# A change to a kernel

A Trainium2 kernel in raw Bass. Each change is traced through the code before it is run; then its result is given, and at the end why.

## The inputs

From the reference program:

~~~python
D_MODEL = 1024
BATCH = 1
SEQ = 1024
DEPTH = 1
CHUNK = 64
Q_BLOCK = 128
FOX_HEAD_DIM = 64
FOX_WIDTH = D_MODEL // 2
FOX_HEADS = FOX_WIDTH // FOX_HEAD_DIM
MLSTM_HEAD_DIM = 128
MLSTM_WIDTH = D_MODEL - FOX_WIDTH
MLSTM_HEADS = MLSTM_WIDTH // MLSTM_HEAD_DIM
MIX_WIDTH = FOX_WIDTH + MLSTM_WIDTH
CONV_WIDTH = 4
D_FF = 2816
N_MOD = 9
EPS = 1e-6
IN_SIZES = (FOX_WIDTH, FOX_WIDTH, FOX_WIDTH, FOX_HEADS,
            MLSTM_WIDTH, MLSTM_WIDTH, MLSTM_WIDTH, MLSTM_WIDTH, MLSTM_HEADS, MLSTM_HEADS)
IN_COLS = sum(IN_SIZES)
kernel_name = 'hymba_fox_mlstm_macaron_adaln'
_drawn_inputs = setup_inputs
def setup_inputs(seed: int = 0) -> dict:
    key = jax.random.key(seed)
    ks = jax.random.split(key, 20)
    f32 = jnp.float32
    def dense(k, shape, fan_in):
        return jax.random.normal(k, shape, f32) * fan_in ** -0.5
    def small(k, shape, s=0.02):
        return jax.random.normal(k, shape, f32) * s
    L = DEPTH
    return {
        'x': jax.random.normal(ks[0], (BATCH, SEQ, D_MODEL), f32),
        'c': jax.random.normal(ks[1], (BATCH, D_MODEL), f32),
        'w_ada': dense(ks[2], (L, D_MODEL, N_MOD * D_MODEL), D_MODEL),
        'b_ada': small(ks[3], (L, N_MOD * D_MODEL)),
        'w_ffn1_in': dense(ks[4], (L, D_MODEL, 2 * D_FF), D_MODEL),
        'w_ffn1_out': dense(ks[5], (L, D_FF, D_MODEL), D_FF),
        'w_mix_in': dense(ks[6], (L, D_MODEL, IN_COLS), D_MODEL),
        'b_fox_f': jnp.linspace(1.0, 5.0, FOX_HEADS, dtype=f32)[None] + small(ks[7], (L, FOX_HEADS), 0.1),
        'b_m_i': small(ks[8], (L, MLSTM_HEADS), 0.1),
        'b_m_f': jnp.linspace(3.0, 6.0, MLSTM_HEADS, dtype=f32)[None] + small(ks[9], (L, MLSTM_HEADS), 0.1),
        'w_conv': dense(ks[10], (L, CONV_WIDTH, 2 * MLSTM_WIDTH), CONV_WIDTH),
        'b_conv': small(ks[11], (L, 2 * MLSTM_WIDTH)),
        'g_mhn': 1.0 + small(ks[12], (L, MLSTM_WIDTH)),
        'w_mix_out': dense(ks[13], (L, MIX_WIDTH, D_MODEL), MIX_WIDTH),
        'w_ffn2_in': dense(ks[14], (L, D_MODEL, 2 * D_FF), D_MODEL),
        'w_ffn2_out': dense(ks[15], (L, D_FF, D_MODEL), D_FF),
        'g_final': 1.0 + small(ks[16], (D_MODEL,)),
    }
def setup_inputs(seed=0):
    import zlib
    import numpy as np
    out = dict(_drawn_inputs(seed))
    spreads = {}
    factors = {'b_m_i': 64.0, 'b_conv': 8.0, 'g_mhn': 24.86, 'g_final': 2.836}
    for name, (base, spread) in spreads.items():
        noise = np.random.default_rng([zlib.crc32(name.encode()), seed]).standard_normal(out[name].shape)
        drawn = base * np.exp(spread * noise) if base else spread * noise
        out[name] = jnp.asarray(drawn.astype(out[name].dtype))
    for name, factor in factors.items():
        out[name] = (out[name] * factor).astype(out[name].dtype)
    return out
~~~

## The kernel

This version passes the check below. Parts that the changes do not touch are left out, as marked.

~~~python
from contextlib import ExitStack
import concourse.bass as bass
from concourse import mybir
F32 = mybir.dt.float32
F32R = mybir.dt.float32r
BF16 = mybir.dt.bfloat16
ALU = mybir.AluOpType
ACT = mybir.ActivationFunctionType
AX = mybir.AxisListType
P = 128
BANK = 512
EPS = 1e-6
NEG = -1e30
class Core:
    X, H_HI, H_LO = 0, 32, 64
# ... lines 16 to 25 left out
    def __init__(self, nc, ctx, x):
# ... lines 27 to 31 left out
        self.ident = self.sb("ident", [P, P])
# ... lines 33 to 38 left out
        self.bank = ctx.enter_context(nc.psum_tensor("bank", [P, 8, BANK], F32))
# ... lines 40 to 55 left out
class Norm:
    def __init__(self, core, tag, shift, scale1, junk, xn, first_bank, places=None, dve_tiles=(5, 7),
# ... lines 58 to 72 left out
        self.lo_done = s(f"{tag}_lo_done")
# ... lines 74 to 110 left out
    def turn(self, pe, t):
# ... lines 112 to 114 left out
        if t >= 2:
            pe.wait_ge(self.lo_done, 2 * (t - 2) + 2)
        for half in range(2):
            for k in range(4):
                mm = pe.transpose(c.bank[:, self.bank_of(t) + half, k * P:(k + 1) * P],
                                  self.xn[t][:, (4 * half + k) * P:(4 * half + k + 1) * P], c.ident[:, :])
# ... lines 121 to 129 left out
    def keep_lo(self, dve, t):
        for half in range(2):
            dve.wait_ge(self.hi_done, 2 * t + half + 1)
            dve.tensor_tensor(self._h(self.c.h_lo, t, half), self._turned(t, half),
                              self._h(self.c.h_hi, t, half).bitcast(F32),
                              ALU.subtract).then_inc(self.lo_done, 1)
# ... lines 136 to 146 left out
    def halve_dve(self, dve, t, hv, stored):
        for half in range(2):
            turned = self._turned(t, half)
            dve.wait_ge(self.hi_done, 4 * t + 2 * half + 2 if t < 4 else 2 * t + half + 9)
            if t < 4 or half:
                dve.tensor_tensor(self._h(self.c.h_lo, t, half), turned, self._h(self.c.h_hi, t, half).bitcast(F32),
                                  ALU.subtract).then_inc(self.lo_done, 1)
# ... lines 154 to 165 left out
    def turn_halved(self, pe, t, hv):
# ... lines 167 to 169 left out
        for half in range(2):
            if 2 <= t < 6:
                pe.wait_ge(self.lo_done, 2 * (t - 2) + half + 1)
            elif t >= 6:
                pe.wait_ge(hv.made[("t1", "t3")[half]], t - 5)
            for k in range(4):
                mm = pe.transpose(c.bank[:, self.bank_of(t) + half, k * P:(k + 1) * P],
                                  self.xn[t][:, (4 * half + k) * P:(4 * half + k + 1) * P], c.ident[:, :])
            mm.then_inc(self.turned, 1)
class HalvedInput:
    OF = {"p1": "b11", "p2": "b21", "p3": "b22", "p6": "t2", "p7": "t3", "p5": "t1", "p4": "t4"}
# ... lines 181 to 190 left out
    def start(self, tag, by_tile):
        s = self.c.sem
        cut = ("t1", "t2", "t3", "t4") if by_tile else self.OPS + ("b12",)
# ... lines 194 to 196 left out
        self.lo_done = {op: s(f"{tag}_{op}_lo_done") for op in cut}
# ... lines 198 to 218 left out
        h = self.c.h_lo
        return {"b11": h[:, k, 0:BANK], "b21": h[:, 4 + k, 0:BANK], "t3": h[:, k, BANK:2 * BANK],
                "b22": h[:, 4 + k, BANK:2 * BANK], "t1": self.t1_lo[:, k, :], "t2": self.t2_lo[:, k, :],
                "t4": self.t4_lo[:, k, :]}[op]
    def cut_hi(self, act, op, ready=None):
        for k in range(4):
            if op in self.made:
                self.wait_made(act, op, k)
            if ready is not None:
                act.wait_ge(ready, k + 1)
            act.copy(self.hi(op, k), self.source(op, k)).then_inc(self.hi_done[op], 1)
    def cut_lo(self, eng, op, after=None, ks=range(4)):
        for k in ks:
            eng.wait_ge(self.hi_done[op], k + 1)
            if after is not None:
                self.wait_made(eng, after, k)
            eng.tensor_tensor(self.lo(op, k), self.source(op, k), self.hi(op, k).bitcast(F32),
                              ALU.subtract).then_inc(self.lo_done[op], 1)
    def cut_plain_lo(self, dve, op, k):
        dve.wait_ge(self.hi_done[op], k + 1)
        dve.tensor_tensor(self.plain_lo(op, k), self.source(op, k), self.hi(op, k).bitcast(F32), ALU.subtract)\
            .then_inc(self.plain_lo_done[op], 1)
    def make_t1(self, dve, ready=None, ks=range(4)):
        for k in ks:
            if ready is not None:
                dve.wait_ge(ready, k + 1)
            dve.wait_ge(self.lo_done["b11"], k + 1)
            dve.tensor_tensor(self.source("t1", k), self.source("b12", k), self.source("b11", k),
                              ALU.subtract).then_inc(self.made["t1"], 1)
    def make_t2(self, dve, ready=None, ks=range(4)):
        for k in ks:
            if ready is not None:
                dve.wait_ge(ready, k + 1)
            dve.wait_ge(self.made["t1"], k + 1)
            dve.tensor_tensor(self.source("t2", k), self.source("b22", k), self.source("t1", k),
                              ALU.subtract).then_inc(self.made["t2"], 1)
    def make_t3(self, pool, ready=None):
        for k in range(4):
            if ready is not None:
                pool.wait_ge(ready, k + 1)
            pool.wait_ge(self.made["t1"], k + 1)
            pool.tensor_tensor(self.source("t3", k), self.source("b22", k), self.source("b12", k),
                               ALU.subtract).then_inc(self.made["t3"], 1)
    def make_t4(self, dve):
        for k in range(4):
            self.wait_made(dve, "t2", k)
            if not self.by_tile:
                dve.wait_ge(self.lo_done["b21"], k + 1)
            dve.tensor_tensor(self.source("t4", k), self.source("b21", k), self.source("t2", k),
                              ALU.subtract).then_inc(self.made["t4"], 1)
# ... lines 269 to 275 stand in the diff
        self.skip = 1 if plain else 0
        if plain:
            self.extra = [core.at(f"{tag}_in_extra{i}", [P, BANK], core.G + 4 + 2 * i, F32R) for i in range(2)]
        self.steps = w_in.shape[2] // (4 * P)
        self.src = w_in.rearrange("a (k p) (g f b n) -> (a p) k g f b n", p=P, g=2, f=2, n=P)
        self.loaded = [core.kept_sem(f"{tag}_in_loaded{j}") for j in range(2)]
        self.summed = core.kept_sem(f"{tag}_in_summed")
        self.hi_done, self.lo_done = core.kept_sem(f"{tag}_in_hi_done"), core.kept_sem(f"{tag}_in_lo_done")
    def order(self, b):
        return self.LATER if b else self.first
    def before(self, b):
        return 0 if b == 0 else self.N * (b - self.skip) + 8 * self.skip
    def after(self, b, p, g):
        return self.before(b) + 2 * self.order(b).index(p) + g + 1
    def load(self, sp, b):
        for g in range(2):
            for f in range(2):
                sp.dma_start(self.buf.raw_in[b % 2][:, g, f, :, :], self.src[:, :, g, f, b, :])\
                    .then_inc(self.loaded[b % 2], 16)
    def block(self, b, g, f, k):
        return self.buf.raw_in[b % 2][:, g, f, 4 * k:4 * k + 4, :].rearrange("p k n -> p (k n)")
    def source(self, b, m):
        if self.plain and b == 0:
            return self.block(0, m % 2, m // 2 % 2, m // 4)
        g, p = m % 2, self.order(b)[m // 2]
        return {"p1": self.block(b, g, 0, 0), "p2": self.block(b, g, 0, 1), "p6": self.block(b, g, 0, 0),
                "p7": self.block(b, g, 1, 0), "p5": self.buf.s1[:, g, :], "p3": self.block(b, g, 0, 1),
                "p4": self.block(b, g, 1, 1)}[p]
    def hi(self, q):
        i = q % self.R
        if self.plain and q == 7:
            return self.extra[0][:, :]
        return self.buf.ring_a_hi[:, i, :] if i < 3 else self.buf.ring_b[:, i - 3, 0, :]
    def lo(self, q):
        i = q % self.R
        if self.plain and q == 7:
            return self.extra[1][:, :]
        return self.buf.ring_a_lo[:, i, :] if i < 3 else self.buf.ring_b[:, i - 3, 1, :]
# ... lines 314 to 320 stand in the diff
        pool.wait_ge(self.summed, 8 * (b - self.skip) + 1 + g)
        pool.tensor_tensor(self.block(b, g, 1, 0), self.block(b, g, 0, 0), self.block(b, g, 1, 0),
                           ALU.subtract).then_inc(self.summed, 1)
    def sum13(self, pool, b):
        for g in range(2):
            self.sum1(pool, b, g)
        for g in range(2):
            self.sum3(pool, b, g)
    def sum2(self, pool, b):
        for g in range(2):
            pool.wait_ge(self.lo_done, self.before(b) + 1 + g)
            pool.wait_ge(self.summed, 8 * (b - self.skip) + 3 + g)
            pool.tensor_tensor(self.block(b, g, 0, 0), self.buf.s1[:, g, :], self.block(b, g, 0, 0),
# ... lines 334 to 340 stand in the diff
    def cut_hi(self, act, b, m, freed=None):
        q, p = self.before(b) + m, self.order(b)[m // 2]
        if m < 2:
            act.wait_ge(self.loaded[b % 2], 64 * (b // 2) + 64)
        if p in self.SUM and b >= self.skip:
            act.wait_ge(self.summed, 8 * (b - self.skip) + self.SUM[p] + m % 2)
        if q >= self.R and b >= self.skip:
            act.wait_ge(freed, q - self.R + 1)
        act.copy(self.hi(q), self.source(b, m)).then_inc(self.hi_done, 1)
    def cut_lo(self, pool, b, m):
        q = self.before(b) + m
        pool.wait_ge(self.hi_done, q + 1)
        pool.tensor_tensor(self.lo(q), self.source(b, m), self.hi(q).bitcast(F32), ALU.subtract)\
            .then_inc(self.lo_done, 1)
class FfnBuffers:
    def __init__(self, core, w_ada):
        c, KD, D = core, core.KD, core.D
        M = w_ada.shape[2] // D
        self.raw_in = [c.at(f"ffn_raw_in{j}", [P, 2, 2, KD, P], c.W_RAW[j]) for j in range(2)]
        self.ring_a_hi = c.at("ffn_ring_a_hi", [P, 3, BANK], c.RING_A, F32R)
        self.ring_a_lo = c.at("ffn_ring_a_lo", [P, 3, BANK], c.RING_A + 6, F32R)
        self.ring_b = c.at("ffn_ring_b", [P, 4, 2, BANK], c.RING_B, F32R)
        self.s1 = c.at("ffn_s1", [P, 2, BANK], c.S_TEMP)
        self.g = c.at("ffn_g", [P, 4, BANK], c.G)
        self.u = c.at("ffn_u", [P, 4, BANK], c.U)
        self.ada_ring = c.at("ada_ring", [P, 4, 2 * D], c.ADA_RING)
        self.ada_more = c.at("ada_more", [P, 2, 2 * D], c.G)
        self.lead_acc = c.at("ada_lead_acc", [P, 2 * D], c.LEAD_ACC)
        self.start_junk = c.at("start_junk", [P, D], c.START_JUNK)
        self.start_xn = c.at("start_xn", [P, 2, D], c.START_XN)
        self.rest = c.at("ada_rest", [P, 3, Start.COLS], c.ADA)
        at = [c.SMALL]
        def small(name, shape):
            kb = at[0]
            at[0] += -(-shape[1] * 4 // 32) * 32 / 1024
            return c.at(name, shape, kb)
        self.c_act = small("c_act", [P, KD])
        self.brow = small("b_ada_rows", [(M + 1) * KD, P])
        self.bcol = small("b_ada_cols", [P, M * KD])
        self.mcol = small("mod_cols", [P, M * KD])
        self.mrow = small("mod_row_tiles", [(M - 2) * KD, P])
        self.ones = small("ada_ones", [P, 1])
        self.t_low = c.at("ffn_t_low", [P, 3, BANK], c.T_LOW)
        self.t_high = c.at("ffn_t_high", [P, 8, BANK], c.T_HIGH)
        self.a_stage = c.at("ffn_a_stage", [P, 12, BANK], c.A_STAGE)
        self.w_stage = c.at("ffn_w_stage", [P, 12, BANK], c.W_STAGE)
        op = lambda n, j, i: c.at(f"ffn_{n}{j}", [P, 2, BANK], c.OPS[j] + 4 * i, F32R)
        self.a_hi, self.a_lo = [op("a_hi", j, 0) for j in range(2)], [op("a_lo", j, 1) for j in range(2)]
        self.w_hi, self.w_lo = [op("w_hi", j, 2) for j in range(2)], [op("w_lo", j, 3) for j in range(2)]
        self.tmp = c.at("ffn_tmp", [P, 2, BANK], c.TMP)
# ... lines 391 to 398 left out
class Start:
# ... lines 400 to 432 left out
    def wait_summed(self, eng, k):
        if k in self.BY_PE:
            eng.wait_ge(self.summed_by_pe, self.BY_PE.index(k) + 1)
        else:
            eng.wait_ge(self.summed, self.BY_DVE.index(k) + 1)
# ... lines 438 to 470 left out
    def pool_part(self, pool):
        c = self.c
        pool.memset(c.ident[:, :], 0.0).then_inc(self.consts, 1)
        pool.wait_ge(self.consts, 1)
        pool.affine_select(out=c.ident[:, :], in_=c.ident[:, :], compare_op=ALU.not_equal,
# ... lines 476 to 522 left out
    def turn(self, pe, t):
# ... lines 524 to 528 left out
        for half in range(2):
            for k in range(4):
                mm = pe.transpose(c.bank[:, 4 + 2 * (t % 2) + half, k * P:(k + 1) * P],
                                  self.xn[t % 2][:, (4 * half + k) * P:(4 * half + k + 1) * P], c.ident[:, :])
            mm.then_inc(self.turned, 1)
    def pe_lead(self, pe):
# ... lines 535 to 537 left out
        pe.transpose(c.bank[:, 0, 0:(self.M + 1) * KD], self.brow[:, :],
                     c.ident[0:(self.M + 1) * KD, 0:(self.M + 1) * KD]).then_inc(self.b_turned, 1)
# ... lines 540 to 643 left out
    def pe_finish(self, pe):
        pe.wait_ge(self.rest_final, 4)
        pe.transpose(self.c.bank[0:(self.M - 2) * self.c.KD, 7, 0:P], self.mcol[:, 2 * self.c.KD:], self.c.ident[:, :])\
# ... lines 647 to 650 left out
class PlainStep:
    def __init__(self, core, halved, weights, start, part):
        self.c, self.hv, self.weights, self.start, self.part = core, halved, weights, start, part
# ... lines 654 to 699 left out
        for bank, i in ((4, U2), (6, U3)):
# ... lines 701 to 747 left out
    def tensor(self, pe, p_ready):
        c, hv, w, st = self.c, self.hv, self.weights, self.start
        for half in range(2):
            for k in range(8):
                op = self.op(k, half)
                if half == 0:
# ... lines 754 to 756 left out
                    if k % 4 == 0:
                        pe.wait_ge(w.lo_done, k + 4)
                    pe.wait_ge(hv.lo_done[op], k % 4 + 1)
# ... lines 760 to 781 left out
class FfnOut:
    ORDER = ("p1", "p5", "p6", "p3", "p7", "p2", "p4")
    X = ("p1", "p6", "p7", "p4")
    FRESH = ("p1", "p5", "p2")
    A = ("a11", "s1", "s2", "s4", "s3", "a12", "a22")
    W = {"p1": "w11", "p5": "w12", "p6": "w22", "p3": "w22", "p7": "w11", "p2": "w21", "p4": "w21"}
    SUMS = ("p5", "p6", "p7", "p4")
    TARGET = {"p1": (0, 0), "p5": (1, 1), "p6": (0, 1), "p3": (0, 1), "p7": (1, 1), "p2": (0, 0), "p4": (1, 0)}
# ... lines 790 to 793 left out
    def __init__(self, core, tag, buf, w_out, spill):
# ... lines 795 to 800 left out
        self.hi_done, self.lo_done = s("out_hi_done"), s("out_lo_done")
# ... lines 802 to 806 left out
    def n_of(self, p, j):
        return self.ORDER.index(p) * self.J + j
    def load_a(self, sp, n):
        if n >= self.STAGES:
            sp.wait_ge(self.lo_done, 2 * (n - self.STAGES) + 1)
        sp.dma_start(self.buf.a_stage[:, n % self.STAGES, :], self.spill[n, :, :])\
            .then_inc(self.a_loaded[n % self.STAGES], 16)
    def load_w(self, sp, n):
        p, j = self.items[n]
        if n >= self.STAGES:
            sp.wait_ge(self.lo_done, 2 * (n - self.STAGES) + 2)
        f, d = int(self.W[p][1]) - 1, int(self.W[p][2]) - 1
        dst = self.buf.t_row(j) if p == "p1" else self.buf.w_stage[:, n % self.STAGES, :]
# ... lines 820 to 825 left out
    def w_source(self, n):
        p, j = self.items[n]
        return self.buf.t_row(j) if p in ("p1", "p5", "p6", "p4") else self.buf.w_stage[:, n % self.STAGES, :]
# ... lines 829 to 837 left out
    def sum_w(self, dve, n):
# ... lines 839 to 843 left out
        before = self.ORDER[self.ORDER.index(p) - 1] if p != "p7" else "p6"
        dve.wait_ge(self.lo_done, 2 * self.n_of(before if p != "p4" else "p7", j) + 2)
        if p == "p7":
# ... lines 847 to 849 left out
    def cut_hi(self, act, n):
# ... lines 851 to 855 left out
        if p in self.SUMS:
            act.wait_ge(self.w_summed, self.SUMS.index(p) * self.J + j + 1)
# ... lines 858 to 860 left out
    def cut_lo(self, dve, n):
        for i, (hi, lo, source) in enumerate(((self.buf.a_hi, self.buf.a_lo, self.a_source(n)),
                                              (self.buf.w_hi, self.buf.w_lo, self.w_source(n)))):
            dve.wait_ge(self.hi_done, 2 * n + 1 + i)
            dve.tensor_tensor(self.op(lo, n), source, self.op(hi, n).bitcast(F32), ALU.subtract)\
                .then_inc(self.lo_done, 1)
    def multiply(self, pe, n):
        p, j = self.items[n]
        at = self.ORDER.index(p)
        pe.wait_ge(self.lo_done, 2 * n + 2)
        for i in range(4):
            bank = (4 if p in self.X else 0) + i
            if j == 0 and p not in ("p1", "p5"):
                before = max(k for k in range(at) if (self.ORDER[k] in self.X) == (p in self.X))
                pe.wait_ge(self.evicted, 4 * before + i + 1)
# ... lines 876 to 886 left out
    def evict(self, dve, p, i):
        at, d = self.ORDER.index(p), self.TARGET[p][1]
# ... lines 889 to 896 left out
    def add(self, dve, p, i):
        at, (h, d) = self.ORDER.index(p), self.TARGET[p]
# ... lines 899 to 903 left out
    def final(self, t):
        return 4 * self.ORDER.index("p2" if t < 4 else "p4") + t % 4 + 1
def ffn(core, tag, buf, halved, weights, w_out, spill, x_dram, gate_row, next_mod=None, g_final=None, out=None,
        start_in=None, after=None, lead=None):
# ... lines 908 to 927 left out
    BANK_OF = {"p1": 0, "p2": 0, "p6": 2, "p7": 2, "p5": 4, "p3": 4, "p4": 2}
    part = lambda which, i: (buf.g, buf.u)[which][:, i, :]
    def p3_early(b):
        return b == 0 and not weights.plain and weights.first == InWeights.FIRST
    def bank_of(b, p):
        return 6 if p3_early(b) and p == "p5" else BANK_OF[p]
    place = {"a11": part(1, C11), "a22": part(1, U3), "a12": part(1, C11), "s1": part(0, U2), "s2": part(0, C11),
             "s3": part(1, U2), "s4": part(0, U3)}
    plain = PlainStep(core, halved, weights, start, part) if start else None
    place_of = lambda b, a: part(1, S1) if b < FIRST and a == "a12" else place[a]
    with nc.Block() as block:
        @block.sync
        def _(sp):
            def store(b, *operands):
                for a in operands:
                    sp.wait_ge(made[a], b + 1)
                    sp.dma_start(spill[fo_operands.index(a) * STEPS + b, :, :], place_of(b, a)).then_inc(spilled[a], 16)
# ... lines 945 to 952 left out
            for b in range(STEPS):
# ... lines 954 to 963 left out
                if b + 2 < STEPS:
                    sp.wait_ge(weights.lo_done, weights.before(b + 1))
                    weights.load(sp, b + 2)
                if rest:
                    start.load_rest(sp, b, 6)
                if start and b == start.STEPS + 1:
                    start.store_rows(sp)
                if b == LAST:
                    sp.wait_ge(weights.lo_done, weights.before(STEPS))
                    for n in range(fo.EARLY):
                        fo.load_a(sp, n)
                        if n < 3:
                            fo.load_w(sp, n)
                store(b, "a22")
                if rest:
                    start.load_rest(sp, b, 7)
                store(b, "s1", "s2", "s3")
                if b >= FIRST:
                    store(b, "a12")
                store(b, "s4")
            for a in fo_operands:
                sp.wait_ge(spilled[a], 16 * STEPS)
            sp.wait_ge(p_ready, weights.before(STEPS))
            for n in range(len(fo.items)):
                if n >= fo.EARLY:
                    fo.load_a(sp, n)
                if n >= 3:
                    fo.load_w(sp, n)
                if n == 4:
                    sp.dma_start(buf.gate[:, :], core.mod(gate_row)).then_inc(fo.gate_loaded, 16)
                if n in fo.X_AT:
                    t = fo.X_AT.index(n)
                    if lead and t == 0:
                        lead.wait_stored(sp)
                    sp.dma_start(core.xres[:, t, :], x_dram[t * P:(t + 1) * P, :])\
                        .then_inc(fo.x_loaded[t // 4], 16)
                if n == 44:
                    if next_mod is not None:
                        norm.load(sp, next_mod)
                    else:
                        sp.dma_start(buf.scale1[:, :], g_final.partition_broadcast(P)).then_inc(norm.loaded, 16)
            if next_mod is not None:
                sp.wait_ge(fo.lo_done, 2 * (len(fo.items) // fo.STAGES * fo.STAGES))
                after.load(sp)
            else:
                for t in range(NS):
                    sp.wait_ge(norm.scaled, t + 1)
                    sp.dma_start(out[0, t * P:(t + 1) * P, :], core.xres[:, t, :]).then_inc(stored, 16)
                sp.wait_ge(stored, 16 * NS)
        @block.gpsimd
        def _(pool):
            def weight_parts(b):
# ... lines 1016 to 1022 stand in the diff
                        halved.cut_lo(pool, "t3")
                    if b == FIRST and start and m == 7:
                        halved.cut_lo(pool, "b22", after="t2")
            if start:
                start.pool_part(pool)
                weights.sum13(pool, 1)
                halved.make_t3(pool, start.h_b22)
                weight_parts(1)
            else:
                lead.gpsimd(pool)
                for m in range(4, 8):
                    weights.cut_lo(pool, 0, m)
                halved.cut_lo(pool, "t3")
                for m in range(8, N):
                    weights.cut_lo(pool, 0, m)
            for b in range(FIRST + 1, STEPS):
                weights.sum13(pool, b)
                weight_parts(b)
            if next_mod is None:
                for t in range(NS):
                    norm.inverse(pool, t)
            else:
                for t in range(4):
                    norm.inverse(pool, t)
                for t in range(4, NS):
                    norm.inverse(pool, t)
        @block.scalar
        def _(act):
            def keep_s1(b, g):
                act.wait_ge(p_ready, weights.after(b, "p1", g))
                if b and g == 0:
                    act.wait_ge(made["a12"], b)
                elif b > FIRST:
                    act.wait_ge(c21_made, 2 * (b - FIRST))
                elif b:
                    act.wait_ge(spilled["a12"], 16)
                    act.wait_ge(made["s4"], 1)
                act.copy(part(g, S1), core.bank[:, g, :]).then_inc(s1_kept, 1)
            def silu11(b):
                act.wait_ge(p_ready, weights.after(b, "p2", 0))
                if b:
                    act.wait_ge(spilled["s2"], 16 * b)
                    act.wait_ge(made["s4"], b)
                act.activation(part(0, C11), core.bank[:, 0, :], ACT.Silu).then_inc(g11_done, 1)
            def silu(b, i, made):
                act.wait_ge(made, 2 * (b - FIRST) + 1)
                act.activation(part(0, i), part(0, i), ACT.Silu).then_inc(silu_done, 1)
            def next_op(b, m):
                if m < N - weights.R:
                    weights.cut_hi(act, b, m + weights.R, p_ready)
                elif b < LAST:
                    weights.cut_hi(act, b + 1, m + weights.R - N, p_ready)
            if start:
                start.act_lead(act)
                plain.scalar(act, p_ready, g11_done, lambda i: part(0, i), (C11, S1, U2, U3))
            else:
                lead.scalar(act, lambda g: keep_s1(0, g))
                halved.cut_hi(act, "t2")
            for b in range(FIRST, STEPS):
# ... lines 1082 to 1090 stand in the diff
                    if m == 13:
                        silu(b, S1, c21_made)
                    next_op(b, m)
                    if b == FIRST and m in (1, 3, 5):
                        halved.cut_hi(act, {1: "t3", 3: "t1", 5: "t4"}[m])
                    if b == LAST and m in (11, 13):
                        fo.cut_hi(act, (m - 11) // 2)
            for n in range(2, len(fo.items)):
                fo.cut_hi(act, n)
                if 70 <= n < 74:
                    act.wait_ge(fo.added, fo.final(n - 70))
                    norm.square(act, n - 70)
            if next_mod is not None:
                act.wait_ge(fo.lo_done, 2 * len(fo.items) - 1)
                after.cut_hi(act)
            for t in range(NS):
                if next_mod is not None:
                    norm.keep_hi(act, t)
                if t < 4:
                    act.wait_ge(fo.added, fo.final(t + 4))
                    norm.square(act, t + 4)
        @block.vector
        def _(dve):
            def hidden11(b):
                dve.wait_ge(p_ready, weights.after(b, "p2", 1))
                dve.wait_ge(g11_done, b + 1)
                if b:
                    dve.wait_ge(spilled["a12" if b > FIRST else "a11"], 16 * b)
                dve.tensor_tensor(part(1, C11), core.bank[:, 1, :], part(0, C11), ALU.mult).then_inc(made["a11"], 1)
            def sum_onto(b, p, g, src, dst, made):
                dve.wait_ge(p_ready, weights.after(b, p, g))
                dve.tensor_tensor(dst, core.bank[:, bank_of(b, p) + g, :], src, ALU.add).then_inc(made, 1)
            def make_u2(b, g):
                dve.wait_ge(s1_kept, 2 * (b - FIRST) + 1 + g)
                if b:
                    dve.wait_ge(spilled[("s1", "s3")[g]], 16 * b)
                    dve.wait_ge(made["s2"], b)
                sum_onto(b, "p6", g, part(g, S1), part(g, U2), u2_made)
            def make_u3(b, g):
                if b:
                    dve.wait_ge(spilled[("s4", "a22")[g]], 16 * b)
                sum_onto(b, "p7", g, part(g, S1), part(g, U3), u3_made)
            def make_c22(b, g):
                dve.wait_ge(u3_made, 2 * (b - FIRST) + 1 + g)
                sum_onto(b, "p5", g, part(g, U3), part(g, U3), c22_made)
            def make_c12(b, g):
                dve.wait_ge(u2_made, 2 * (b - FIRST) + 1 + g)
                if p3_early(b):
                    sum_onto(b, "p5", g, part(g, U2), part(g, U2), p5_added)
                    dve.wait_ge(p5_added, g + 1)
                sum_onto(b, "p3", g, part(g, U2), part(g, U2), c12_made)
            def make_c21(b, g):
# ... lines 1143 to 1145 left out
                sum_onto(b, "p4", g, part(g, S1), part(g, (S1, C11)[g]), c21_made)
# ... lines 1147 to 1150 left out
            def sums123(b):
                for op, in0, in1, how, after in (("s1", part(1, U2), part(1, U3), ALU.add, (a21_made, made["a22"])),
                                                 ("s2", place["s1"], part(1, C11), ALU.subtract, (made["s1"],)),
                                                 ("s3", part(1, C11), part(1, U2), ALU.subtract, (made["s2"],))):
                    for sem in after:
# ... lines 1156 to 1160 left out
            if start:
                start.dve_lead(dve, weights)
                plain.vector(dve)
                halved.make_t4(dve)
                plain.hidden(dve, 1, C11, part(1, C11), g11_done, 1, plain.ready, 2, made["a11"])
                plain.hidden(dve, 3, S1, part(1, S1), plain.silu_done, 1, plain.ready, 4, made["a12"])
                halved.cut_lo(dve, "t2", after="t4")
                plain.hidden(dve, 5, U2, part(1, U2), plain.silu_done, 2, p_ready, 6, a21_made)
                plain.hidden(dve, 7, U3, part(1, U3), plain.silu_done, 3, p_ready, 8, made["a22"])
                sums123(0)
                sum4(0)
            else:
                lead.vector(dve)
                halved.make_t4(dve)
                halved.cut_lo(dve, "t2", after="t4")
            for b in range(FIRST, STEPS):
# ... lines 1177 to 1187 left out
                if b == FIRST:
                    halved.cut_lo(dve, "t1", after="t2", ks=(0, 1))
                make_u2(b, 1)
                if b == FIRST:
                    halved.cut_lo(dve, "t1", after="t2", ks=(2, 3))
# ... lines 1193 to 1230 left out
            for n in range(1, len(fo.items)):
# ... lines 1232 to 1234 left out
                if at >= 1 and j in fo.EVICT_AT[at == 6]:
                    fo.evict(dve, fo.ORDER[at - 1], fo.EVICT_AT[at == 6].index(j))
                if at >= 1 and j - 1 in fo.EVICT_AT[at == 6]:
                    fo.add(dve, fo.ORDER[at - 1], fo.EVICT_AT[at == 6].index(j - 1))
# ... lines 1239 to 1243 left out
            if next_mod is not None:
                norm.scale(dve, 3)
                dve.wait_ge(fo.lo_done, 2 * len(fo.items))
                after.cut_lo(dve)
            else:
                scale_out(3)
            for t in range(NS + 2):
                if t < 4:
                    fo.evict(dve, "p4", t)
                if 1 <= t < 5:
                    fo.add(dve, "p4", t - 1)
# ... lines 1255 to 1263 left out
        def _(pe):
            def product(b, m):
                q, g, p, e = weights.before(b) + m, m % 2, weights.order(b)[m // 2], b - FIRST
                op, fresh = HalvedInput.OF[p], p in ("p1", "p6", "p5") or (p3_early(b) and p == "p3")
                dst = core.bank[:, bank_of(b, p) + g, :]
                pe.wait_ge(weights.lo_done, q + 1)
                if p == "p1" and b:
                    pe.wait_ge((g11_done, made["a11"])[g], b)
                if p == "p2":
                    pe.wait_ge(s1_kept, 2 * e + 1 + g)
                if p == "p6" and e:
                    pe.wait_ge(c21_made, 2 * e - 1 + g)
                elif p == "p6" and b:
                    pe.wait_ge((plain.silu_done, made["a12"])[g], 1)
                if p == "p7":
                    pe.wait_ge(u2_made, 2 * e + 1 + g)
                if p == "p5" and e:
                    pe.wait_ge(c12_made, 2 * e - 1 + g)
                elif p == "p5" and b:
                    pe.wait_ge((plain.silu_done, a21_made)[g], (2, 1)[g])
                if p == "p3" and not p3_early(b):
                    pe.wait_ge(c22_made, 2 * e + 1 + g)
                if p == "p4":
                    pe.wait_ge(u3_made, 2 * e + 1 + g)
                if lead and b == 0:
                    lead.before(pe, p, g)
                for k in range(4):
                    if e == 0 and g == 0 and op in halved.lo_done:
                        pe.wait_ge(halved.lo_done[op], k + 1)
# ... lines 1293 to 1298 left out
            if start:
                start.pe_lead(pe)
                plain.tensor(pe, p_ready)
# ... lines 1302 to 1316 left out
            if next_mod is not None:
                for t in range(NS):
                    norm.turn(pe, t)
                    if 2 <= t < 6:
                        pe.wait_ge(norm.lo_done, 2 * (t - 2) + 2)
                        pe.wait_ge(fo.evicted, 4 * len(fo.ORDER) - 4 + t - 1)
                        after.first_values(pe, t - 2)
# ... lines 1324 to 1339 left out
class MixerStart:
    EARLY = 4
    def __init__(self, core, w_mix_in, b_fox_f, b_m_i, b_m_f, w_conv, b_conv, g_mhn):
        KD = core.KD
        FH, MH, TAPS = b_fox_f.shape[1], b_m_i.shape[1], w_conv.shape[1]
        NG = FH + 2 * MH
        self.core, self.biases, self.w_conv, self.b_conv, self.g_mhn = (core, (b_fox_f, b_m_i, b_m_f), w_conv,
                                                                        b_conv, g_mhn)
# ... lines 1348 to 1386 left out
        with self.core.nc.allow_non_contiguous_dma(reason="16 gate columns"):
# ... lines 1388 to 1419 left out
def mixer(core, ms, w_mix_in, b_fox_f, b_m_i, b_m_f, w_conv, b_conv, g_mhn, w_mix_out,
          gate_row, x_spill):
    nc, KD, D, S, NS = core.nc, core.KD, core.D, core.S, core.NS
    FH, MH = b_fox_f.shape[1], b_m_i.shape[1]
# ... lines 1424 to 1467 left out
    pv_ready, y_done = s("pv_ready"), s("y_done")
# ... lines 1469 to 1502 left out
    before = esb("before", [P, NS, FH])
# ... lines 1504 to 1512 left out
    rinv = core.at("mx_rinv", [P, 4, P], 120)
# ... lines 1514 to 1562 left out
    def token_product(pe, k, t, bank=None):
# ... lines 1564 to 1567 left out
    def by_token(pe, c, ready, before, done_already=lambda k, t: False, bank_of=lambda t: None):
        for k in range(KD):
# ... lines 1570 to 1572 left out
            for t in range(NS):
                if done_already(k, t):
                    continue
                before(k, t)
# ... lines 1577 to 1607 left out
    with nc.Block() as block:
# ... lines 1609 to 1665 left out
        def _(pool):
# ... lines 1667 to 1677 left out
            pool.tensor_copy(ident_b[:, :], core.ident[:, :]).then_inc(pool_set, 1)
# ... lines 1679 to 1731 left out
        def _(act):
# ... lines 1733 to 1749 left out
            def keep_qk(p, g):
                half = slice((g % 2) * BANK, (g % 2 + 1) * BANK)
                act.wait_ge(fq_ready, p * 4 + (QK_ORDER.index(g) + 1))
# ... lines 1753 to 1764 left out
            def keep_pt(p, n, first):
                w = min((BLOCK[n] + 1) * P, BANK)
                act.wait_ge(pt_ready, p * PER + (n + 1))
                if not (first and n < 4):
                    act.wait_ge(pv_ready, p * NS + (n // 2 - 1))
                act.copy(pt_of(n, 0, w), turned_bank(n, 0)[:, 0:w]).then_inc(pt_act, 1)
            def keep_rinv(p, q, first):
                act.wait_ge(pv_ready, p * NS + (q + 1))
                if not (first and q < 2):
                    act.wait_ge(y_done, p * NS + (q - 1))
                act.copy(rinv[:, 2 + q % 2, :], core.bank[:, 6 + q % 2, P:2 * P]).then_inc(rinv_kept, 1)
# ... lines 1776 to 1877 left out
        def _(dve):
# ... lines 1879 to 1902 left out
            link(dve.memset(before[:, 0, :], 0.0))
            for t in range(1, NS):
                link(dve.tensor_tensor(before[:, t, :], before[:, t - 1, :], total[:, t - 1, 0:FH], ALU.add))
            link(dve.tensor_tensor(rows_in[:, 0:FH, :], gates(cum_in, 0, FH), gates(before, 0, FH), ALU.add))
# ... lines 1907 to 1913 left out
            def cut_qk(p, g):
                half = slice((g % 2) * BANK, (g % 2 + 1) * BANK)
                hi, lo = ((fq_hi, fq_lo), (fk_hi, fk_lo))[g // 2]
                dve.wait_ge(fq_kept, p * 4 + (QK_ORDER.index(g) + 1))
# ... lines 1918 to 1934 left out
            def keep_pt(p, n, first):
# ... lines 1936 to 1939 left out
                if not (first and n < 4):
                    dve.wait_ge(pv_ready, p * NS + (n // 2 - 1))
                dve.tensor_copy(pt_of(n, BANK, w), core.bank[:, 5, 0:w - BANK]).then_inc(pt_dve, 1)
            def invert(p, q, first):
                dve.wait_ge(prob_done, p * PER + (2 * q + 2))
                if not (first and q < 2):
                    dve.wait_ge(pv_ready, p * NS + (q - 1))
                dve.reciprocal(rinv[:, q % 2, :].rearrange("p (e d) -> p e d", e=2),
                               rowsum[:, 2 * q:2 * q + 2].unsqueeze(2).to_broadcast([P, 2, HD]))\
                    .then_inc(rinv_made, 1)
            def normalise(p, q):
                dve.wait_ge(rinv_kept, p * NS + (q + 1))
                i = BLOCK[2 * q]
                dve.tensor_tensor(yT_fox[:, bass.ds(p, 1), i * P:(i + 1) * P].rearrange("p a s -> p (a s)"),
                                  core.bank[:, 6 + q % 2, 0:P], rinv[:, 2 + q % 2, :], ALU.mult).then_inc(y_done, 1)
# ... lines 1955 to 2079 left out
        def _(pe):
            pe.wait_ge(small_loaded, 16 * 8)
            pe.transpose(core.bank[:, 0, 0:NCONST], const_rows[:, :], core.ident[0:NCONST, 0:NCONST])\
# ... lines 2083 to 2092 left out
            for t in range(NS):
                if t % 4 == 0:
                    pe.wait_ge(zrow_kept, t // 4 + 1)
                mm = pe.transpose(core.bank[:, 1, t * 2 * NG:(t + 1) * 2 * NG], zrows[0:2 * NG, t * P:(t + 1) * P],
                                  core.ident[0:2 * NG, 0:2 * NG])
# ... lines 2098 to 2127 left out
            pe.transpose(core.bank[0:NR * NS, 6, 0:P], rows_in[:, :, :].rearrange("p r t -> p (r t)"),
                         core.ident[:, :]).then_inc(rows_turned, 1)
            project_qk(0, 2)
            def scores(p, q, first):
                i = BLOCK[2 * q]
                w, rows = (i + 1) * P, slice(i * P, (i + 1) * P)
                heads = [slice(e * HD, (e + 1) * HD) for e in range(2)]
                if q == 0:
                    pe.wait_ge(fq_cut, p * 4 + 3)
                    if first:
                        pe.wait_ge(rows_kept, 1)
                if BLOCK[2 * q] == NS // 2 - 1:
                    pe.wait_ge(fq_cut, p * 4 + 4)
                if not (first and q == 0):
                    pe.wait_ge(logit_done, p * PER + 2 * q)
                for b in range((w + BANK - 1) // BANK):
                    k0, k1 = b * BANK, min((b + 1) * BANK, w)
                    k2 = max(k1, k0 + 2 * P)
                    for m, (left, right) in enumerate(((fq_hi, fk_hi), (fq_hi, fk_lo), (fq_lo, fk_hi))):
                        for e in range(2):
                            pe.matmul(core.bank[:, 2 * e + b, 0:k2 - k0], left[heads[e], rows], right[heads[e], k0:k2],
                                      start=(m == 0), stop=(m == 2 and k1 < w))
                for e in range(2):
                    pe.matmul(core.bank[:, 2 * e + b, k1 - k0 - P:k1 - k0], ident_b[:, :], mask_f[:, :],
                              start=False, stop=True).then_inc(score_ready, 1)
            def turn_prob(p, n, first):
                i = BLOCK[n]
                pe.wait_ge(prob_done, p * PER + (n + 1))
                if n >= 1:
                    pe.wait_ge(pt_act, p * PER + (n if n <= SHORT else n - 1))
                    if n <= SHORT + 1:
                        pe.wait_ge(pt_dve, p * LONG[-1] + LONG[n - 1])
                elif not first:
                    pe.wait_ge(pt_act, p * PER)
                for j in range(i + 1):
                    mm = pe.transpose(turned_bank(n, j // 4)[:, (j % 4) * P:(j % 4 + 1) * P],
                                      prob[:, n % RP, j * P:(j + 1) * P], core.ident[:, :])
                mm.then_inc(pt_ready, 1)
            def values(p, q, first):
                i, bank = BLOCK[2 * q], core.bank[:, 6 + q % 2, :]
                pe.wait_ge(pt_act, p * PER + (2 * q + 2))
                if LONG[2 * q + 1] > (LONG[2 * q - 1] if q else 0):
                    pe.wait_ge(pt_dve, p * LONG[-1] + LONG[2 * q + 1])
                if not (first and q < 2):
                    pe.wait_ge(y_done, p * NS + (q - 1))
                if q == 1:
                    pe.wait_ge(fq_cut, p * 4 + 4)
                for j in range(i + 1):
                    for e in range(2):
                        pe.matmul(bank[e * HD:(e + 1) * HD, 0:P], v_fox[:, j, bass.ds(p * (2 * HD) + e * HD, HD)],
                                  pt_of(2 * q + e, j * P, (j + 1) * P), start=(j == 0), stop=(j == i))
# ... lines 2179 to 2186 stand in the diff
                    scores(p, q, first)
                    if q in (6, 7):
                        values(p, q - 2, first)
                        turn_rinv(p, q - 2)
                        turn_prob(p, 2 * q - 2, first)
                    else:
                        turn_prob(p, 2 * q - 2, first)
                        if q == 1:
                            project_q0(p, first, range(KD - 2, KD))
                        else:
                            values(p, q - 2, first)
                            turn_rinv(p, q - 2)
                    turn_prob(p, 2 * q - 1, first)
                    if q in STEP_OF and not last:
                        if STEP_OF[q] % 2:
                            pe.wait_ge(logit_done, p * PER + NS)
                        project_qk(p + 1, STEP_OF[q])
                turn_prob(p, PER - 2, first)
                turn_prob(p, PER - 1, first)
                values(p, NS - 2, first)
                values(p, NS - 1, first)
                turn_rinv(p, NS - 2)
                turn_rinv(p, NS - 1)
                if not last:
                    scores(p + 1, 0, False)
            scores(0, 0, True)
            for p in range(PAIRS):
                fox_body(p, p == 0, p == PAIRS - 1)
            def mv_waits(k, t):
                if k == 0 and t in (0, 4):
                    if t == 0:
                        pe.wait_ge(logit_done, PAIRS * PER)
                    else:
                        pe.wait_ge(y_done, PAIRS * NS)
            by_token(pe, C_MV, v_ready, mv_waits)
            def project(h, g):
                slot, c = head_w(3 * h + g // 2)
                if g % 2 == 0:
                    pe.wait_ge(w_lo_done[slot], c + 1)
                if g >= 4:
                    pe.wait_ge(x_kept, h * X_PER + (g - 3))
                elif h > 0:
                    pe.wait_ge(x_kept, h * X_PER - (g == 0))
                by_feature(pe, core.bank[:, g % 4, :], slot, g % 2).then_inc(x_ready, 1)
            pe.wait_ge(v_kept_even, NS)
            pe.wait_ge(v_kept_odd, NS)
            for g in range(4):
                project(0, g)
            def turn_out(done):
                for j in range(NS):
                    if j % 4 == 0:
                        pe.wait_ge(yb_done, done + (j // 4 + 1))
                    mm = pe.transpose(core.bank[:, (7, 4)[j // 4], j % 4 * P:(j % 4 + 1) * P], o_all[:, j, 0:P],
                                      core.ident[:, :])
# ... lines 2241 to 2255 left out
            def ml_body(h, first, last):
# ... lines 2257 to 2274 left out
                for j in range(NS):
                    mm = pe.transpose(core.bank[:, 4 + j // 4, c_of(j % 4)], mkT[:, c_of(j)], core.ident[:, :])
# ... lines 2277 to 2296 left out
                for j in range(NS):
                    mm = pe.transpose(core.bank[:, (7, 4)[j // 4], c_of(j % 4)], dec[:, c_of(j)],
                                      core.ident[:, :])
# ... lines 2300 to 2331 left out
class OutProjection:
    def __init__(self, core, ms, halved, weights, kept, w_mix_out, x_spill, next_mod):
        self.c, self.ms, self.hv, self.weights, self.x_spill, self.next_mod = core, ms, halved, weights, x_spill, next_mod
# ... lines 2335 to 2377 left out
        ms, norm, weights, NS = self.ms, self.norm, self.weights, self.c.NS
# ... lines 2379 to 2490 left out
    def before(self, pe, p, g):
        NS, norm, made = self.c.NS, self.norm, self.hv.made
        if p == "p1" and g == 0:
            pe.wait_ge(norm.lo_done, 8)
            pe.wait_ge(self.added, 2 * NS - 2)
        if p == "p3" and g == 0:
            pe.wait_ge(norm.lo_done, 12)
            pe.wait_ge(made["t3"], NS - 5)
        if p == "p5" and g == 0:
            pe.wait_ge(made["t3"], NS - 4)
# ... lines 2501 to 2506 left out
def program(nc, x, c, w_ada, b_ada, w_ffn1_in, w_ffn1_out, w_mix_in, b_fox_f, b_m_i, b_m_f,
            w_conv, b_conv, g_mhn, w_mix_out, w_ffn2_in, w_ffn2_out, g_final, out):
    with ExitStack() as ctx:
        core = Core(nc, ctx, x)
# ... lines 2511 to 2514 left out
        ffn1_weights = InWeights(core, "f1", buf, w_ffn1_in, InWeights.LATER, plain=True)
        ffn2_weights = InWeights(core, "f2", buf, w_ffn2_in, InWeights.FIRST)
        ms = MixerStart(core, w_mix_in, b_fox_f, b_m_i, b_m_f, w_conv, b_conv, g_mhn)
        ffn(core, "f1", buf, halved, ffn1_weights, w_ffn1_out, hidden, x[0], 2, next_mod=3,
            start_in=(x, c, w_ada, b_ada), after=ms)
# ... lines 2520 to 2542 left out
~~~

## The check

Each version is built for the chip and then run in the instruction-level simulator with its race detector on. The run must end, and the outputs must be finite and agree with the reference within bounds. A version can fail by a data race, a semaphore race, a deadlock, NaN or inf, wrong values, a read of memory that it has not written, or a refusal by the build. The simulator fills memory that was never written with NaN and refuses most reads of bytes that still belong to an earlier tile. The race detector takes semaphore waits and drains, with what follows from them, as order. Queue order serves between TensorE's matmuls and transposes, except in the row-tile case below; on another engine it does not order a compute instruction's write after an earlier compute instruction's read, whatever the distance. It also counts as data races, when nothing orders them, two engines on one PSUM bank and 32-partition quadrant, reads included; two matmuls from different row tiles of one tiling mode into one bank and quadrant; and two Pool instructions in which different Q7 cores both read or both write the same 16 partitions, the cores being counted from each operand's start partition. A wait on an engine's compute instruction covers its earlier compute instructions. Most reads of SBUF or PSUM bytes last written under another tensor's name are refused, padding included.

## Change 1, to the kernel above

~~~diff
--- before.py
+++ after.py
@@ -269,7 +269,7 @@
 class InWeights:
     N, R = 14, 7
     FIRST = ("p1", "p2", "p3", "p6", "p7", "p5", "p4")
-    LATER = ("p1", "p2", "p6", "p7", "p5", "p3", "p4")
+    LATER = ("p1", "p5", "p2", "p6", "p7", "p3", "p4")
     SUM = {"p5": 1, "p7": 3, "p6": 5, "p3": 7}
     def __init__(self, core, tag, buf, w_in, first, plain=False):
         self.c, self.buf, self.first, self.plain = core, buf, first, plain
@@ -314,7 +314,7 @@
     def sum1(self, pool, b, g):
         pool.wait_ge(self.loaded[b % 2], 64 * (b // 2) + 64)
         if b > self.skip:
-            pool.wait_ge(self.lo_done, self.after(b - 1, "p5", 1))
+            pool.wait_ge(self.lo_done, max(self.after(b - 1, op, 1) for op in ("p5", "p6")))
         pool.tensor_tensor(self.buf.s1[:, g, :], self.block(b, g, 1, 0), self.block(b, g, 1, 1), ALU.add)\
             .then_inc(self.summed, 1)
     def sum3(self, pool, b, g):
@@ -334,7 +334,7 @@
                                ALU.subtract).then_inc(self.summed, 1)
     def sum4(self, pool, b):
         for g in range(2):
-            pool.wait_ge(self.lo_done, self.before(b) + 3 + g)
+            pool.wait_ge(self.lo_done, self.after(b, "p2", g))
             pool.wait_ge(self.summed, 8 * (b - self.skip) + 5 + g)
             pool.tensor_tensor(self.block(b, g, 0, 1), self.block(b, g, 0, 1), self.block(b, g, 0, 0),
                                ALU.subtract).then_inc(self.summed, 1)
@@ -1016,7 +1016,7 @@
                 for m in range(N):
                     if m == 2:
                         weights.sum2(pool, b)
-                    if m == 4:
+                    if m == 2 * weights.order(b).index("p2") + 2:
                         weights.sum4(pool, b)
                     weights.cut_lo(pool, b, m)
                     if b == FIRST and start and m == 5:
@@ -1082,9 +1082,9 @@
                 for m in range(N):
                     if m < 2 and (b or start):
                         keep_s1(b, m)
-                    if m == 2:
+                    if weights.order(b)[m // 2] == "p2" and m % 2 == 0:
                         silu11(b)
-                    if weights.order(b)[m // 2] == "p5" and m % 2:
+                    if m == (11 if p3_early(b) else 10):
                         silu(b, U3, c22_made)
                     if m == 11:
                         silu(b, U2, c12_made)
@@ -2179,8 +2179,7 @@
             def turn_rinv(p, q):
                 bank = core.bank[:, 6 + q % 2, :]
                 pe.wait_ge(rinv_made, p * NS + (q + 1))
-                pe.matmul(bank[:, P:2 * P], rinv[:, q % 2, :], core.ident[:, :], start=True, stop=True)\
-                    .then_inc(pv_ready, 1)
+                pe.transpose(bank[:, P:2 * P], rinv[:, q % 2, :], core.ident[:, :]).then_inc(pv_ready, 1)
             def fox_body(p, first, last):
                 project_q0(p, first, range(0, KD - 2))
                 for q in range(1, NS):
~~~

### Trace

1. The diff, hunk by hunk.
 - `LATER` moves p5 from m=8,9 to m=2,3. p2 becomes m=4,5, p6 6,7, p7 8,9; p3 and p4 stay at 10,11 and 12,13.
 - `sum1`: the wait on `lo_done` before overwriting `s1` becomes the maximum over p5 and p6 of block b-1.
 - `sum4`: the `lo_done` wait becomes `after(b, "p2", g)`.
 - `weight_parts`: `sum4` is issued at p2's index times 2, plus 2.
 - ACT loop: `silu11` moves to p2's even m; the silu of U3 moves to m=10, or 11 where `p3_early(b)`.
 - `turn_rinv`: a matmul by the identity becomes `pe.transpose` into bank 6 + q%2, columns P:2P.

2. `sum1`. The readers of `s1` are the p5 cuts and `sum2`, whose results feed p6. With the new order, `after(b-1,"p5",1)` = before+4 and `after(b-1,"p6",1)` = before+8, so the maximum is before+8. The p6 low cut waits on `hi_done`, and the ACT cut behind that waits `summed` 5 + m%2, which `sum2` posts. Both `sum2` reads are therefore finished before `s1` is overwritten. Closed by the maximum. For the second FFN, b-1=0 uses `FIRST`, where p5 (index 5) gives the larger count, 12, as before.

3. `sum4`. It overwrites block(b,g,0,1), which p2 reads. In the new order `after(b,"p2",g)` = before+5+g, the low cuts at m=4,5. It is issued at m = 2*2+2 = 6, behind those cuts on Pool, so Pool does not wait on itself. For `FIRST` order the formula gives before+3+g and m=4, the old numbers. The order of `summed` increments stays sum1, sum3, sum2, sum4, so `SUM` still holds. p3 at m=10 waits 7+m%2. Closed.

4. PSUM banks. p5 opens banks 4,5 at m=2,3 and p3 adds there at m=10,11. Does p5 run over the previous block's c12? `if p == "p5" and e: pe.wait_ge(c12_made, 2 * e - 1 + g)` covers it; for e=1, g=0 the wait is 1. For e=0, b=1 in the first FFN, the waits are `plain.silu_done` 2 and `a21_made` 1, the consumers of the plain step's bank 4 pair. p3 waits `c22_made`, so the read of p5 alone comes before accumulation. The data flow is preserved here.

5. ACT silu placement. At m=4 `silu11` waits `p_ready` = before+5, product 4, whose high cut was issued in an earlier trip. At m=10 the silu of U3 waits `c22_made`, which needs p7 (m=8) and p5 (m=2). Neither needs a cut issued at or after ACT's trip 10: product 9 uses the cut from trip 2. This closes for a steady block.

6. First block, left operands. Moving p5 also moves its operand: `OF` has `"p5": "t1"`. In `product`, `if e == 0 and g == 0 and op in halved.lo_done: pe.wait_ge(halved.lo_done[op], k + 1)` makes p5 wait for the cut t1. The key exists, since `cut_lo` increments `self.lo_done[op]` for "t1". In the second FFN e=0 is b=0, ordered by `FIRST` with p5 at m=10, so nothing moves there. In the first FFN the plain step is block 0 and the operand schedule is keyed to `b == FIRST` in the loop from FIRST; the definition of FIRST is left out, but `sum13(pool, 1)` followed by `weight_parts(1)` and then `range(FIRST + 1, STEPS)` fixes FIRST=1. `order(1)` is `LATER`, since b is nonzero. Thus p5 is now the second product of that block.

7. When is t1 cut high? ACT issues `halved.cut_hi(act, {1: "t3", 3: "t1", 5: "t4"}[m])` after `next_op(b, m)` in the same trip. Run with b=1, N=14, R=7, skip=1: before(1)=8.
 - m=0: `next_op` cuts item 7, q=15, waiting `p_ready` 9: product 0 (p1).
 - m=1: item 8, q=16, `p_ready` 10; then t3 is cut.
 - m=2: item 9, q=17, `act.wait_ge(freed, q - self.R + 1)` = 11: product 2, which is p5 with g=0.
 - m=3: item 10 waits 12, and only afterwards is t1 cut.
 Product 2 on PE waits `halved.lo_done["t1"]` 1. `cut_lo` for t1 waits `hi_done["t1"]` 1, posted only by ACT's trip 3. ACT is stopped in trip 2 at `p_ready` 11, which product 2 alone can supply, because PE posts products in order. That is a cycle.

8. Could an earlier cut of t1 satisfy it? The printed DVE cuts of t1 sit after the plain step, in the same block: `halved.cut_lo(dve, "t1", after="t2", ks=(0, 1))`, then `make_u2(b, 1)`, then ks=(2, 3). `make_u2(b,1)` runs `dve.wait_ge(p_ready, weights.after(b, "p6", 1))` = 8+2*3+2 = 16, product 7. Product 2 at k=2 waits `lo_done["t1"]` 3, which lies behind that call. Thus DVE forms a second, independent cycle: PE at p5 needs t1 part 3, DVE at u2 needs p6, and p6 is queued behind p5. Even an unseen early high cut would leave this cycle. Under the old order p6 (m=4,5) preceded p5 (m=8,9), so both closed.

9. `turn_rinv`. `rinv` comes from `core.at` without a dtype, as does `ident` from `sb`; neighbouring transposes use fp32 `core.ident` into the fp32 `bank`. A full 128 by 128 input gives a 128-column fp32 output, the same place, with `pv_ready` still incremented on the instruction. The result is the same transpose; the Trainium skill's PSUM page says an fp32 transpose output carries the input dtype uncast. No fault appears.

10. Weighing. The hunks for `s1`, `sum4`, the silus and the transpose hold. The first FFN's block 1 stops on every schedule: PE at p5 waits for t1, ACT waits for p5 before it cuts t1, and DVE waits for p6 before it finishes t1. No printed line breaks either cycle, and nothing earlier is seen to fail. The forecast is a deadlock.

Verdict before the run: it deadlocks (chance of passing: 3 in 100).

### Result

The version deadlocked.

~~~text
DeadlockException: Deadlock detected!
simulate(): machine quiescent with 35 timeline(s) still parked — deadlock:
  core 0 I-156: parked on SemWait { wait: SyncWait { sync_type: semaphore, id: 151, ant_name: Some("f1_a11_made"), wait_mode: sem_ge_imm, wait_value: Some(2), wait_reg: None }, receive_overhead_ns: 0 }
  core 0 I-1570: parked on SemWait { wait: SyncWait { sync_type: semaphore, id: 142, ant_name: Some("f1_p_ready"), wait_mode: sem_ge_imm, wait_value: Some(11), wait_reg: None }, receive_overhead_ns: 8 }
  core 0 I-2723: parked on SemWait { wait: SyncWait { sync_type: semaphore, id: 142, ant_name: Some("f1_p_ready"), wait_mode: sem_ge_imm, wait_value: Some(14), wait_reg: None }, receive_overhead_ns: 11 }
  core 0 I-4593: parked on SemWait { wait: SyncWait { sync_type: semaphore, id: 135, ant_name: Some("f1_t1_lo_done"), wait_mode: sem_ge_imm, wait_value: Some(1), wait_reg: None }, receive_overhead_ns: 29 }
[cut]
~~~

## Trying a fix

Steps 7 and 8 found the cycle. `f1_t1_lo_done` 1 is PE's wait before p5 of block 1, `f1_p_ready` 11 is ACT's wait in trip 2, and 14 is DVE's `hidden11`, ahead of its t1 cuts. `f1_a11_made` 2 is SP's later wait; the message is cut. Block 1 needs the former order.

~~~diff
--- before.py
+++ after.py
@@ -270,4 +270,5 @@
     N, R = 14, 7
     FIRST = ("p1", "p2", "p3", "p6", "p7", "p5", "p4")
+    AFTER_PLAIN = ("p1", "p2", "p6", "p7", "p5", "p3", "p4")
     LATER = ("p1", "p5", "p2", "p6", "p7", "p3", "p4")
     SUM = {"p5": 1, "p7": 3, "p6": 5, "p3": 7}
@@ -283,5 +284,5 @@
         self.hi_done, self.lo_done = core.kept_sem(f"{tag}_in_hi_done"), core.kept_sem(f"{tag}_in_lo_done")
     def order(self, b):
-        return self.LATER if b else self.first
+        return self.LATER if b > self.skip else self.first
     def before(self, b):
         return 0 if b == 0 else self.N * (b - self.skip) + 8 * self.skip
@@ -2512,5 +2513,5 @@
         hidden = nc.dram_tensor("hidden", (7 * w_ffn1_out.shape[1] // (2 * P), P, BANK), F32, kind="Internal").ap()
         x_spill = nc.dram_tensor("x_spill", (core.S, core.D), F32, kind="Internal").ap()
-        ffn1_weights = InWeights(core, "f1", buf, w_ffn1_in, InWeights.LATER, plain=True)
+        ffn1_weights = InWeights(core, "f1", buf, w_ffn1_in, InWeights.AFTER_PLAIN, plain=True)
         ffn2_weights = InWeights(core, "f2", buf, w_ffn2_in, InWeights.FIRST)
         ms = MixerStart(core, w_mix_in, b_fox_f, b_m_i, b_m_f, w_conv, b_conv, g_mhn)
~~~

Block 1 of the first FFN gets p5 back at m=8, after its t1 cuts; `skip` is 0 in the second FFN, so its orders stay. `sum1` of block 2 waits for 10 counts within block 1, as originally. The new risk is ACT in trip 9 waiting for the next block's `sum1`, but Pool needs only high cuts issued by trip 6. Later p5 products wait for the previous c12. Left-out lines tied to the order remain the doubt. Chance of passing: 88 in 100.

The patched version passed the check.

The run confirms that the stall of block 1 is gone; the patched version was not run on a chip. It cures the fault by order, not by added waits, and gives up the early p5 in that one block. Keeping it there would mean moving the t1 cuts on ACT and DVE. That `hidden11` precedes those cuts and that SP holds the wait for `f1_a11_made` were likely readings: both calls stand in left-out lines.

## Why change 1 failed

The rule is that of a wait for a count: a `wait_ge` never passes when the increments that do not lie behind it fall short of its count. Before the change, p5 stood fifth in `LATER`, behind p6, so the products that ACT and DVE awaited before the t1 cuts did not themselves need those cuts. A chip would hang too; the Trainium skill's page on debugging hangs lists unsatisfiable semaphore waits as a cause.

The trace in hindsight. Step 7 decided it: its 11 for ACT and 1 for PE are two of the parked values. Step 8's second cycle is sound as queue order, since `make_u2(b, 1)` needs 8+6+1+1 = 16 before the last t1 parts. The run, however, shows 14 parked, so DVE likely stopped earlier, in `hidden11`, whose call is in left-out lines. Step 6 inferred FIRST=1 rather than reading it; the parked `f1_p_ready` 11 fits that. The patched version keeps the hunks of steps 2, 3, 5 and 9 and passes with them, though no run tested any of them alone.

To carry over. When a product order is permuted, check the first block that uses it, where operands are still being made. For each moved product, find which trip of the other engines issues its operand's cut and what that engine must wait for before that trip.
